# A change to a kernel

A Trainium2 kernel in raw Bass. Each change is traced through the code before it is run; then its result is given, and at the end why.

## The inputs

From the reference program:

~~~python
D_MODEL = 1024
BATCH = 1
SEQ = 256
DEPTH = 2
HEAD_DIM = 64
RET_HEADS = 4
FOX_HEADS = 4
RWKV_HEADS = 4
RET_W = RET_HEADS * HEAD_DIM
FOX_W = FOX_HEADS * HEAD_DIM
RWKV_W = RWKV_HEADS * HEAD_DIM
RET_CHUNK = 128
FOX_BLOCK = 128
ROPE_BASE = 10000.0
DECAY_LORA = 64
AAA_LORA = 64
GATE_LORA = 128
N_BRANCH = 3
D_FF = -(-(8 * D_MODEL) // (3 * 256)) * 256
NORM_EPS = 1e-6
RET_GN_EPS = 1e-5
RWKV_GN_EPS = 64e-5
RET_COLS = 4 * RET_W
FOX_COLS = 3 * FOX_W + FOX_HEADS
RWKV_COLS = 3 * RWKV_W + DECAY_LORA + AAA_LORA + GATE_LORA
GATE_COLS = N_BRANCH * D_MODEL
IN_COLS = RET_COLS + FOX_COLS + RWKV_COLS + GATE_COLS
GRID_W = 64
NQ_A = 4
NKV_A = 2
NQ_B = 4
NKV_B = 2
NH_C = 4
NQ_D = 4
NKV_D = 2
DIFF_DIM = HEAD_DIM // 2
BRANCH_W = 4 * HEAD_DIM
D_MIX = 4 * BRANCH_W
D_IN = (2 * NQ_A + 2 * NKV_A) * HEAD_DIM + (2 * NQ_B + 2 * NKV_B) * HEAD_DIM + 4 * NH_C * HEAD_DIM + (2 * NQ_D + 2 * NKV_D) * 2 * DIFF_DIM
Q_BLOCK = 128
WINDOW = 128
NA_KH = 8
NA_KW = 16
EPS = 1e-6
def setup_inputs(seed=0):
    out = dict(first_inputs(seed))
    for name, value in second_inputs(seed + 1).items():
        if name != "x":
            out[name + "_2"] = value
    return out
def setup_inputs(seed=0):
    import zlib
    import numpy as np
    out = dict(_drawn_inputs(seed))
    spreads = {}
    factors = {'ret_gn': 5.982,
     'fox_q_norm': 8.0,
     'fox_k_norm': 8.0,
     'rwkv_k_k': 8.0,
     'rwkv_k_a': 5.208,
     'rwkv_gn': 5.814,
     'norm_g_2': 6.055,
     'qn_a_2': 8.0,
     'kn_a_2': 8.0,
     'sink_b_2': 8.0,
     'rpb_c_2': 8.0,
     'lam_k1_2': 2.983,
     'lam_q2_2': 6.989,
     'lam_k2_2': 8.0,
     'subln_d_2': 8.0,
     'final_g_2': 2.783}
    for name, (base, spread) in spreads.items():
        noise = np.random.default_rng([zlib.crc32(name.encode()), seed]).standard_normal(out[name].shape)
        drawn = base * np.exp(spread * noise) if base else spread * noise
        out[name] = __import__('jax').numpy.asarray(drawn.astype(out[name].dtype))
    for name, factor in factors.items():
        out[name] = (out[name] * factor).astype(out[name].dtype)
    return out
~~~

## The kernel

This version passes the check below. Parts that the changes do not touch are left out, as marked.

~~~python
from contextlib import ExitStack
import numpy as np
import concourse.bass as bass
from concourse import mybir
F32 = mybir.dt.float32
F32R = mybir.dt.float32r
ALU = mybir.AluOpType
ACT = mybir.ActivationFunctionType
AX = mybir.AxisListType
P = 128
D = 1024
KT = D // P
S = 256
# ... lines 14 to 134 left out
def build(nc, x_in, w_in, w_fox, lora_w, p_all, w_out, w_gate_up, w_down, cols, vec1, mu, w_in2, w_out2,
          vec2, rpb, tables, out):
    with ExitStack() as ctx:
# ... lines 138 to 159 left out
        scratch = sb("scratch", [P, 14336])
# ... lines 161 to 210 left out
        ff_t = scratch[:, 7168:8192].rearrange("p (b c) -> p b c", b=2)
# ... lines 212 to 469 left out
        def _(sp):
# ... lines 471 to 477 left out
            def block_tile(w, ll, it, part):
                return w[ll, bass.ds(it, 1), part].rearrange("l o p n -> (l o p) n")
            for l in range(DEPTH):
# ... lines 481 to 510 left out
                def ffn_loads(it, half, free):
                    b = 3 * half
                    load(ring_in, [free[0]], b, ring[:, b, :], block_tile(w_gate_up, ll, it, 0))
                    load(ring_in, [free[1]], b + 1, ring[:, b + 1, :], block_tile(w_gate_up, ll, it, 1))
                    load(ring_in, [free[2]], b + 2, ring[:, b + 2, :], block_tile(w_down, ll, it, 0))
                def two_before(it):
                    return [w_lo[part].after(l, it - 1) for part in range(3)]
# ... lines 518 to 544 left out
        def _(pe):
# ... lines 546 to 975 left out
            def ffn(l):
                e = 2 * l + 1
                def gate_up(it, half, first=False):
                    for part in range(2):
                        pe.wait_ge(*w_lo[part].after(l, it + 1))
                        if not first:
                            pe.wait_ge(*ff_added[part].after(l, it))
# ... lines 983 to 999 left out
                def down(it, half, end=False, pair=2, first=False):
                    pe.wait_ge(*ff_act.after(l, it + 1))
                    pe.wait_ge(*w_lo[2].after(l, it + 1))
# ... lines 1003 to 1242 left out
        def _(act):
# ... lines 1244 to 1360 left out
            for l in range(DEPTH):
# ... lines 1362 to 1483 left out
                def high(part, it, half, use, used=None, pair=None):
# ... lines 1485 to 1488 left out
                def ff_gate(it, half):
                    act.wait_ge(*ff_gr.after(l, it + 1))
                    f(ff_e[:, half, :], ff_e[:, half, :], ACT.Silu).then_inc(ff_ex.sem, 1)
                def ff_beside_copy(it, half, part):
                    act.wait_ge(*ff_gu.after(l, it * 2 + 1 + part))
                    for f_ in range(2):
                        last = f((ff_e, ff_t)[part][:, half, f_ * S:f_ * S + S], bank[2 * part + f_][:, 0:S], ACT.Copy)
                    last.then_inc(ff_beside[part].sem, 1)
                def ff_step(it, half, use, copied=False):
                    if not copied:
                        ff_beside_copy(it, half, 0)
                    high(0, it + 1, 1 - half, use, ff_gu.after(l, it * 2 + 1))
                    ff_gate(it, half)
                    ff_beside_copy(it, half, 1)
                    high(1, it + 1, 1 - half, use)
# ... lines 1504 to 1672 left out
        def _(dve):
# ... lines 1674 to 1846 left out
            for l in range(DEPTH):
# ... lines 1848 to 2058 left out
                        w = rows_of(o)
                        last = tt(m_s[w, n, :, w], source[w], put(w_fe[w, n], 2, HD), ALU.mult)
                    last.then_inc(rt_s.sem, 1)
                def state_step(n):
                    dve.wait_ge(*rt_sm.after(l, n))
                    a = w_state.rearrange("p (i v) -> p i v", i=2)
                    tt(a, bank[6][:, S:S + P].rearrange("p (i v) -> p i v", i=2), m_h[n // 2][:, n % 2], ALU.add)
                    fence()
                    state(n, a)
                    fence()
                def heads_of(t):
                    return w_y[:, t * W4:(t + 1) * W4].rearrange("p (h c) -> p h c", h=NH)
                def centred(t):
                    dve.wait_ge(*rt_yc.after(l, t + 1))
                    centre(heads_of(t), heads_of(t), 4, st[:, 88 + 8 * t:92 + 8 * t])
                def variance(t):
                    head_sums(w_c2.rearrange("p (h c) -> p h c", h=NH), heads_of(t), st[:, 88 + 8 * t:92 + 8 * t]).then_inc(rt_ysq.sem, 1)
                def third_gates():
                    dve.wait_ge(*g_out.after(l, 23))
                    for half in range(2):
                        g_ = gate[:, 4 * half:4 * half + 4, :]
                        tt(g_, g_, put(root[:], 1, 4), ALU.mult).then_inc(gt_n.sem, 1)
                dve.wait_ge(*rt_hc.after(l, 1))
                dve.wait_ge(*rw_fe.after(l, 1))
                state(0, m_h[0][:, 0])
                dve.wait_ge(*rt_rq.after(l, 1))
                for t in range(NT):
                    for c in range(2):
                        src = bank[6 + c][:, t * S:(t + 1) * S].rearrange("p (i a c) -> p i a c", i=2, a=2)
                        tt(m_rq[t][:, c], src[:, :, 0], m_art[t][:, :, 1, rows_of(c)], ALU.add)
                        last = tt(m_g[t][:, c], src[:, :, 1], put(id2, 1, 2), ALU.add)
                last.then_inc(rt_rqc.sem, 1)
                state_step(1)
                centred(0)
                state_step(2)
                variance(0)
                merged(0)
                third_gates()
                centred(1)
                variance(1)
                merged(1)
                normed(0)
                finished(0)
                merged(2)
                merged(3)
                normed(1)
                finished(1)
                def merged_low(f2):
                    dve.wait_ge(*mt_hi.after(l, f2 + 1))
                    c = slice(2 * f2, 2 * f2 + 2)
                    tt(mT_low[:, c, :], mT[:, c, :], mT_high[:, c, :].bitcast(F32), ALU.subtract).then_inc(mt_lo.sem, 1)
                def out_low(q):
                    dve.wait_ge(*wo_hi.after(l, q + 2))
                    tt(wo_low[q][:], ring[:, SLOT1[26 + q], :].rearrange("p (k n) -> p k n", k=2), wo_high[q][:].bitcast(F32),
                       ALU.subtract).then_inc(wo_lo_v.sem, 1)
                for n in range(4, 10):
                    merged(n)
                merged_low(0)
                merged(10)
                merged(11)
                out_low(1)
                merged_low(1)
                out_low(2)
                merged_low(2)
                out_low(3)
                merged_low(3)
                def low(part, it, half, pair=None):
                    dve.wait_ge(*w_hi[part].after(l, it + 1))
                    w = w_split[part if pair is None else pair]
                    tt(w[:, 1, :], ring[:, 3 * half + part, :], w[:, 0, :].bitcast(F32), ALU.subtract)\
                        .then_inc(w_lo[part].sem, 1)
                def ff_add(it, part, to):
                    dve.wait_ge(*ff_beside[part].after(l, it + 1))
                    for f in range(2):
                        c = slice(f * S, f * S + S)
                        last = tt(to[:, c], bank[2 * part + f][:, S:2 * S], to[:, c], ALU.add)
                    last.then_inc(ff_added[part].sem, 1)
                def ff_gate(it, half, added=False):
                    if not added:
                        ff_add(it, 0, ff_e[:, half, :])
# ... lines 2139 to 2148 stand in the diff
                    dve.wait_ge(*ff_ex.after(l, it + 1))
                    tt(t_, ff_e[:, half, :], t_, ALU.mult)
                    fence()
                    cp(a_split[half][:, 0, :], t_)
                    fence()
                    tt(a_split[half][:, 1, :], t_, a_split[half][:, 0, :].bitcast(F32), ALU.subtract).then_inc(ff_act.sem, 1)
                low(0, 0, 0)
                low(1, 0, 0)
                dve.wait_ge(*x_back.after(l, 1))
                def mixed(j):
                    for m in (2 * j, 2 * j + 1):
                        dve.wait_ge(*wo.after(l, m + 1))
                        last = tt(x_mid[:, m, :], x_mid[:, m, :], bank[m][:, 0:S], ALU.add)
                    last.then_inc(x_ready.sem, 1)
                norm(2 * l + 1, mixed, x_mid, h_low)
                fold(2 * l + 1)
                ff_add(0, 0, ff_e[:, 0, :])
                diagonal(2 * l + 1)
                low(0, 1, 1)
                spread(2 * l + 1)
                def ff_step(it, half):
                    ff_gate(it, half)
                    low(0, it + 1, 1 - half)
# ... lines 2172 to 2179 stand in the diff
                    low(2, j * 2 + 1, 1)
                    ff_step(j * 2 + 2, 0)
                    low(2, j * 2 + 2, 0)
                ff_step(FF_IT - 2, 1)
                low(2, FF_IT - 2, 1)
                ff_gate(FF_IT - 1, 0)
                low(2, FF_IT - 1, 0, pair=0)
                ff_silu(FF_IT - 1, 0)
                for n in range(2):
                    if l + 1 < DEPTH:
                        in_split(l + 1, n, in_hi, in_lo)
                    else:
                        in_split(0, n, in_hi2, in_lo2)
                def fed(j):
                    dve.wait_ge(*ff_end.after(l, j + 1))
                    k = slice(2 * j, 2 * j + 2)
                    tt(fresh[:, k, :], x_mid[:, k, :], bank[4 + j][:].rearrange("p (f s) -> p f s", f=2), ALU.add)\
                        .then_inc(x_ready.sem, 1)
                norm(2 * l + 2, fed, fresh, x_low)
            for l in range(DEPTH):
                for n in range(1 if l else 2, 3):
                    in_split2(l, n)
                fold(2 * DEPTH + l)
                for n in range(3, 5):
                    in_split2(l, n)
                def qk6(c0):
                    return z2[:, :, c0:c0 + 384].rearrange("p t (h c) -> p t h c", c=HD)
                def silu_gate(l, n, c0):
                    dve.wait_ge(*b_eg.after(l, n))
                    return stt(rows4(b_eg_t), rows4(b_eg_t), 1.0, z2[:, :, c0:c0 + W4], ALU.add, ALU.mult)
                def gate_ready(l, n, c0):
                    silu_gate(l, n, c0).then_inc(b_mix.sem, 1)
                def gated_turned(n):
                    dve.wait_ge(*att.y.after(l, n + 1))
                    dve.wait_ge(*b_gT.after(l, n + 1))
                    tt(mixT[n], bank[7][:].rearrange("p (k s) -> p k s", k=2), gT, ALU.mult).then_inc(b_mT.sem, 1)
                def mixed_low(n):
                    dve.wait_ge(*mx_hi.after(l, n + 1))
                    tt(mix_low[n][:], mixT[n], mix_high[n][:].bitcast(F32), ALU.subtract).then_inc(mx_lo.sem, 1)
                def out_low(q, k):
                    dve.wait_ge(*o2_hi.after(l, q + 1))
                    tt(o2_low[q][:, k], ring[:, SLOT2[G2 + q], k * D:(k + 1) * D], o2_high[q][:, k].bitcast(F32), ALU.subtract)\
                        .then_inc(o2_lo.sem, 1)
                def out_lows(q):
                    for k in range(2):
                        out_low(q, k)
                def gated():
                    fence()
                    tt(a_y, a_y, b_eg_t, ALU.mult).then_inc(b_mix.sem, 1)
                dve.wait_ge(*b_out.after(l, 2))
                dve.wait_ge(*x_saved2.after(l, 1))
                a12 = st[:, 100:112].rearrange("p (t h) -> p t h", t=NT)
                head_sums(q_t1, qk6(0), a12).then_inc(b_ss.sem, 1)
                dve.wait_ge(*vec2_in.after(l, 1))
                q0, k0 = VEC2["lam_q1"][0], VEC2["lam_k1"][0]
                tt(st[:, 260:324], vec[:, q0:q0 + 64], vec[:, k0:k0 + 64], ALU.mult)
                fence()
                red(st[:, 200:202], st[:, 260:324].rearrange("p (a c) -> p a c", a=2), AX.X, ALU.add).then_inc(b_lam.sem, 1)
                ts(st[:, 330:394], v2("subln"), v2("one_less"), None, ALU.mult)
                dve.wait_ge(*b_rs.after(l, 1))
                rec(st[:, 112:124], st[:, 112:124])
                fence()
                tt(q_rot, qk6(0), put(st[:, 112:124].rearrange("p (t h) -> p t h", t=NT), 3, HD), ALU.mult)
                fence()
                for h0, h1, n in ((0, 4, "qn_a"), (4, 6, "kn_a")):
                    tt(q_rot[:, :, h0:h1, :], q_rot[:, :, h0:h1, :], put(put(v2(n), 1, h1 - h0), 1, NT), ALU.mult)
                fence()
                rope(q_rot, q_t1, q_t2, q_rot, 6, "axial", 16).then_inc(b_rot.sem, 1)
                for n in range(5, 7):
                    in_split2(l, n)
                gate_ready(l, 1, 512)
                attention(l, att, 0, 4, 1, None, splits={1: lambda l: in_split2(l, 7)})
                dve.wait_ge(*b_out.after(l, 6))
                rope(q_rot, q_t1, q_t2, qk6(768), 6, "full", 32).then_inc(b_rot.sem, 1)
                in_split2(l, 8)
                dve.wait_ge(*b_lame.after(l, 1))
                tt(nlam, st[:, 201:202], st[:, 200:201], ALU.subtract)
                fence()
                tt(nlam, nlam, v2("lam_init"), ALU.subtract)
                gated_turned(0)
# ... lines 2260 to 2271 left out
                rope(q_rot, q_t1, q_t2, qk6(2560), 6, "half", 16).then_inc(b_rot.sem, 1)
# ... lines 2273 to 2438 left out
~~~

## The check

Each version is built for the chip and then run in the instruction-level simulator with its race detector on. The run must end, and the outputs must be finite and agree with the reference within bounds. A version can fail by a data race, a semaphore race, a deadlock, NaN or inf, wrong values, a read of memory that it has not written, or a refusal by the build. The simulator fills memory that was never written with NaN and refuses most reads of bytes that still belong to an earlier tile.

## Change 1, to the kernel above

~~~diff
--- before.py
+++ after.py
@@ -2139,10 +2139,11 @@
                         fence()
                     e = ff_e[:, half, :].rearrange("p (f s) -> p f s", f=2)
                     tt(e, e, put(root[:], 1, 2), ALU.mult).then_inc(ff_gr.sem, 1)
-                def ff_silu(it, half):
+                def ff_silu(it, half, added=False):
                     t_ = ff_t[:, half, :]
-                    ff_add(it, 1, t_)
-                    fence()
+                    if not added:
+                        ff_add(it, 1, t_)
+                        fence()
                     t2 = t_.rearrange("p (f s) -> p f s", f=2)
                     tt(t2, t2, put(root[:], 1, 2), ALU.mult)
                     fence()
@@ -2172,8 +2173,10 @@
                     ff_silu(it, half)
                     low(1, it + 1, 1 - half)
                 ff_gate(0, 0, added=True)
-                ff_silu(0, 0)
+                ff_add(0, 1, ff_t[:, 0, :])
                 low(1, 1, 1)
+                fence()
+                ff_silu(0, 0, added=True)
                 low(2, 0, 0)
                 with dve.Fori(0, FF_IT // 2 - 1) as j:
                     ff_step(j * 2 + 1, 1)
~~~

### Trace

1. Hunk one: `ff_silu` gains `added=False`; with `added=True` it skips `ff_add(it, 1, t_)` and the fence. Buffers: `ff_t[:, half]`, banks 2 and 3, `ff_beside[1]`, `ff_added[1]`. Hunk two: the prologue becomes `ff_add(0, 1, ff_t[:, 0, :])`, `low(1, 1, 1)`, `fence()`, `ff_silu(0, 0, added=True)`, `low(2, 0, 0)`. It touches `w_split[1]`, ring slot 4, `w_hi[1]`, `w_lo[1]` and `ff_act`.

2. Counts over one layer. Before, `ff_silu(0, 0)` gave one `ff_added[1]` and one `ff_act`, and `low(1, 1, 1)` gave one `w_lo[1]`. Afterwards the explicit `ff_add` gives that `ff_added[1]`, the shortened silu gives `ff_act`, and `low` still gives `w_lo[1]`. Trip j=0 runs `ff_step(1, 1)` with `added` at its default, so its add stays. A middle trip and the closing `ff_silu(FF_IT - 1, 0)` also take the default. Every total and every order within one semaphore is unchanged.

3. Is `ff_t` half 0 complete before it is scaled? `ff_add` waits `ff_beside[1].after(l, 1)`, then for f=0,1 adds `bank[2 + f][:, S:2 * S]` into columns 0:256 and 256:512. `low` follows, then `fence()`, then `tt(t2, t2, put(root[:], 1, 2), ALU.mult)`. The Trainium skill says on its VectorE page that a read after write on that engine is not safe by program order alone. The fence stands after both adds and before the dependent read. Its body is left out, but the same helper separates every dependent pair printed here, and it already followed an operation carrying `then_inc`. The removed fence is therefore replaced.

4. Does `low` need a fence against the add before it? It reads `ring[:, 4, :]` and `w_split[1][:, 0, :]` and writes `w_split[1][:, 1, :]`. The add touches banks 2 and 3 and scratch columns 7168:7680. No operand depends on the other instruction. The preceding gate multiply works on `ff_e` half 0, also disjoint from `ff_t`. After silu, `low(2, 0, 0)` writes `w_split[2]`, while silu's tail uses `a_split[0]`; nothing is shared.

5. Is PE still reading `w_split[1]` for tile 0 when `low(1, 1, 1)` overwrites it? DVE waits `w_hi[1].after(l, 2)`. On ACT, `high(1, it + 1, ...)` follows `ff_beside_copy(0, 0, 1)`, whose wait is `ff_gu.after(l, 2)`, the end of the second part of gate_up(0). ACT's increment therefore follows PE's last use, and DVE inherits that order. The move does not weaken it.

6. Can the earlier `low` block for ever, since `ff_act` 1 is now behind it? It needs the second `w_hi[1]`. ACT first needs `ff_gr` 1 for its gate, and DVE posts that in `ff_gate(0, 0, added=True)` beforehand. The copy of part 1 needs `ff_gu` 2, from gate_up(0), which needs the first lows. Could `high(1, 1)` need down(0)? `down` waits both `ff_act.after(l, 1)` and `w_lo[2].after(l, 1)`; the latter comes from `low(2, 0, 0)`, which stood after `low(1, 1, 1)` in the passing code too. A dependency through down(0)'s completion would have blocked the earlier version as well. The body of `high` is left out; its printed waits name no `ff_act`. No cycle appears.

7. What runs earlier now? gate_up(1) part 1 needs `w_lo[1]` 2 and `ff_added[1]` 1. Both can now arrive before silu(0) ends, so PE may overwrite banks 2 and 3 sooner. DVE has finished reading those banks at `ff_added[1]`, and the rest of silu reads no PSUM. ACT read them before `ff_beside[1]`. Thus no bank conflict arises; the PSUM page's rule concerns bank and quadrant, and the remaining silu operands are all in SBUF.

8. Could ACT's work for tile 1 reach half 0? Its copies use `ff_e[:, 1]` and `ff_t[:, 1]`. A return to half 0 means tile 2, whose gate_up needs `w_lo[0]` 3 from `ff_step(1, 1)`, after silu(0) in DVE order. The Silu of tile 1 needs `ff_gr` 2, also later, so `ff_ex` cannot run ahead of the wait for 1.

9. Operands, dtypes and arithmetic are the same as before; only issue order moves, with no new storage. The riskiest new access is the root multiply on `ff_t[:, 0]` after the interposed `low`; the new `fence()` closes it. The remaining doubt lies in the unseen `high` and PE order. The forecast is a pass.

Verdict before the run: it passes the check (chance of passing: 92 in 100).

### Result

The version passed the check.

## Why change 1 passed

A near version failed with a data race:

~~~text
RaceCondition: Single-core race (core 0)
READ(scratch) without proper synchronization with prior op WRITE(scratch) which is DVE instruction #285, but this READ is only synchronized with DVE instructions through #284.
Prior Instruction I-8995 : DVE TensorTensor wait:S[ff_up_beside]>=1 out=[dt.float32@scratch_set+7168:[[14336, 128], [1, 256]]] in=[dt.float32@bank2_set+256:[[512, 128], [1, 256]], dt.float32@scratch_set+7168:[[14336, 128], [1, 256]]] op=AluOpType.add 
[cut]
~~~

From that version to this one:

~~~diff
--- before.py
+++ after.py
@@ -2176,4 +2176,5 @@
                 ff_add(0, 1, ff_t[:, 0, :])
                 low(1, 1, 1)
+                fence()
                 ff_silu(0, 0, added=True)
                 low(2, 0, 0)
~~~

The change opens a gap between the add that fills `ff_t[:, 0, :]` and the multiply that scales it. The weak place is `tt(t2, t2, put(root[:], 1, 2), ALU.mult)`, which reads and rewrites those bytes with `added=True`, so without the `fence()` inside `ff_silu`. The new `fence()` after `low(1, 1, 1)` keeps it right.

The near version differs by that line alone. Its message names the earlier write as DVE #285, `ff_add`'s first add: it waits on `ff_up_beside` >= 1, reads `bank2_set+256` and writes `scratch_set+7168`, 256 wide. The reader was synchronised only through #284. The cut message does not name the reader; it is likely the root multiply.

The interposed `low` is another DVE instruction, but gives no ordering that the detector accepts. The deciding rule, from the message, is that a DVE read of a DVE write needs explicit synchronisation that reaches the writer. The Trainium skill's VectorE page also says that the DRAIN does not make a same-engine read-after-write safe. It measured one intervening DVE operation as removing the stale read on trn2, so the detector is stricter than that measurement.

The other orders hold in the printed lines: `low` shares no operand with the add, and its counts are unchanged.

The trace in hindsight. Step 3 decided it: it placed `fence()` after both adds and before the dependent multiply, the exact line whose absence raised the race. The counts recompute: ring slot 4, `ff_gu` 2, `w_lo[1]` 2, `ff_added[1]` 1, and `w_lo[0]` 3 for tile 2.

One sentence of step 3 is too wide: the helper does not separate every dependent pair printed. Between `ff_add(0, 0, ff_e[:, 0, :])` and the multiply in `ff_gate(0, 0, added=True)` no `fence()` is printed; any fence there would have to be in a helper whose body is left out. The conclusion of step 3 does not need that sentence. 

Step 3 relied on the body of `fence`, left out. Steps 5 and 6 relied on ACT's first-tile sequence and on `high`, also left out. Step 7's "all in SBUF" relied on allocations of `root` and `a_split` that are not printed, and step 4's disjoint buffers relied on those of `w_split`, `ff_e` and `a_split`. The pass settles, for the simulator, that no deadlock or data race arose there.

To carry over. When a DVE write and its dependent DVE read are pulled apart to put independent work between them, check that an explicit fence, or a wait that covers the write, still stands after the write and before the read; the interposed instruction did not satisfy the race detector.
